# A change to a kernel

A Trainium2 kernel in Tile. Each change is traced through the code before it is run; then its result is given, and at the end why.

## The inputs

From the reference program:

~~~python
D_MODEL = 1024
BATCH = 1
SEQ = 256
DEPTH = 2
HEAD_DIM = 64
ROPE_DIM = HEAD_DIM // 4
ROPE_THETA = 500000.0
N_FOX_HEADS = 8
N_DSA_HEADS = 8
N_MOBA_HEADS = D_MODEL // HEAD_DIM
DSA_KV_RANK = 128
DSA_NOPE_DIM = HEAD_DIM - ROPE_DIM
DSA_V_DIM = HEAD_DIM
N_IDX_HEADS = 4
IDX_DIM = 64
DSA_TOPK_MAX = 256
MOBA_BLOCK = 256
MOBA_TOPB_MAX = 3
D_FF = 2816
CONV_WIDTH = 3
Q_BLOCK = 128
MOBA_Q_CHUNK = 16
EPS = 1e-6
N_EVEN = (DEPTH + 1) // 2
N_ODD = DEPTH // 2
FOX_WIDTH = N_FOX_HEADS * HEAD_DIM
DSA_WIDTH = N_DSA_HEADS * HEAD_DIM
EVEN_SIZES = (FOX_WIDTH, FOX_WIDTH, FOX_WIDTH, N_FOX_HEADS, DSA_WIDTH, DSA_KV_RANK, ROPE_DIM,
              N_IDX_HEADS * IDX_DIM, IDX_DIM, N_IDX_HEADS)
EVEN_IN_DIM = sum(EVEN_SIZES)
ODD_IN_DIM = 3 * N_MOBA_HEADS * HEAD_DIM
DEPTH_2 = 1
CHUNK = 64
QBLK = 128
P_DIM = 256
MLA_HEADS = 8
Q_LORA = 256
KV_LORA = 128
NOPE_D = 64
ROPE_D = 32
V_D = 64
ROPE_THETA_2 = 10000.0
ML_HEADS = 4
ML_HD = 128
ML_W = ML_HEADS * ML_HD
CONV_K = 4
def setup_inputs(seed=0):
    out = dict(first_inputs(seed))
    for name, value in second_inputs(seed + 1).items():
        if name != "x":
            out[name + "_2"] = value
    return out
def setup_inputs(seed=0):
    import zlib
    import numpy as np
    out = dict(_drawn_inputs(seed))
    spreads = {}
    factors = {'g_ckv': 4.686,
     'conv_b': 3.63,
     'q_norm_g_2': 3.416,
     'kv_norm_g_2': 2.883,
     'b_igate_2': 200.0,
     'b_router_group_2': 38.053,
     'b_router_expert_2': 15.023,
     'norm_ple_g_2': 68.219,
     'conv_b_2': 4.767,
     'mh_norm_g_2': 3.902,
     'ml_skip_2': 6.017,
     'norm_ffn_g_2': 3.465}
    for name, (base, spread) in spreads.items():
        noise = np.random.default_rng([zlib.crc32(name.encode()), seed]).standard_normal(out[name].shape)
        drawn = base * np.exp(spread * noise) if base else spread * noise
        out[name] = __import__('jax').numpy.asarray(drawn.astype(out[name].dtype))
    for name, factor in factors.items():
        out[name] = (out[name] * factor).astype(out[name].dtype)
    return out
~~~

## The kernel

This version passes the check below. Parts that the changes do not touch are left out, as marked.

~~~python
import math
from collections import deque
from contextlib import ExitStack
import numpy as np
import concourse.bass as bass
import concourse.tile as tile
from concourse import mybir
from concourse._compat import with_exitstack
F32 = mybir.dt.float32
F32R = mybir.dt.float32r
BF = mybir.dt.bfloat16
I32 = mybir.dt.int32
AF = mybir.ActivationFunctionType
OP = mybir.AluOpType
AX = mybir.AxisListType
PSUM = bass.MemoryType.PSUM
T = 256
D = 1024
KD = 8
# ... lines 20 to 34 left out
MOST = (1, 2, 1)
LEAD = (8.0, 4.0, 4.0)
SLACK = (0.0, 0.0, 0.0)
NXT = 2
HOLD = (1, 1, 0)
ABUF, LATE = 3, 1
# ... lines 41 to 46 stand in the diff
    WINDOW, BUSY = 3.413, 0.375
    TABLES = {"Exp": "e", "Ln": "l", "Silu": "s", "Tanh": "s", "Sin": "s"}
    def __init__(self):
        self.at = dict.fromkeys(("pe", "act", "dve", "pool", "sp", "dma"), 0.0)
        self.log, self.rings, self.gone = {}, {}, set()
        self.last = self.floor = 0.0
        self.table, self.off = "-", False
        self.duty = {}
    def now(self):
        return max(self.at["pe"], self.floor)
    @staticmethod
    def box(ap):
        st, n = ap.ap[0]
        st = max(st, 1)
        lo = ap.offset % st
        hi = lo + sum((c - 1) * abs(x) for x, c in ap.ap[1:]) + 1
        w = mybir.dt.size(ap.dtype)
        return ap.offset // st, ap.offset // st + n, lo * w, hi * w
# ... lines 65 to 67 left out
    def ready(self, ap, write=False, eng=None):
        p, q, lo, hi = self.box(ap)
        r = 0.0
        shared = ap.space == PSUM
        for (a, b, c, d), w, end, late, e in self.log.get(ap.tensor.name, ()):
# ... lines 73 to 75 left out
    def used(self, ap):
        return max((x[3] for x in self.log.get(ap.tensor.name, ())), default=0.0)
    def note(self, ap, write, end, late, eng):
        b = self.box(ap)
# ... lines 80 to 84 left out
    def born(self, key, bufs, ap):
        ring = self.rings.setdefault(key, [])
        if len(ring) >= bufs:
            t = max((x[3] for x in self.log.get(ring[-bufs], ())), default=0.0)
# ... lines 89 to 91 left out
    def cost(self, eng, what, outs, ins, func):
        n = max(self.size(x) for x in outs + ins)
        if eng == "pe":
            n = self.size(outs[0])
            if ins[0].dtype in (F32R, BF):
# ... lines 97 to 103 stand in the diff
            t = self.TABLES.get(func)
            c = (0.027 if ins[0].space == PSUM else 0.045) + n * 0.887e-3 + 0.1 * (len(ins) - 1) + 0.09 * (len(outs) - 1)
            if t and self.table not in t:
                self.table = t[0]
                c += 1.28
            return c
        if eng == "dve":
            mild = what in ("tensor_scalar", "tensor_copy") and all(x.space != PSUM for x in outs + ins)
# ... lines 112 to 114 left out
    def issue(self, eng, what, outs, ins, func=None):
        for x in outs + ins:
# ... lines 117 to 120 left out
        s = max([self.at[eng]] + [self.ready(x, False, eng) for x in ins] + [self.ready(x, True, eng) for x in outs])
        if eng == "sp":
            self.at["sp"] = s + 0.45
            n = math.prod(c for _, c in outs[0].ap) * 4
            end = max(s + 1.2, self.at["dma"]) + n / 2 ** 20 * 2.91
            self.at["dma"] = end
            late = end + 0.5
        else:
            c = self.cost(eng, what, outs, ins, func)
            if eng == "pe":
                w = int(s / self.WINDOW)
                self.duty[w] = self.duty.get(w, 0.0) + c
                if self.duty.get(w - 1, 0.0) < self.BUSY * self.WINDOW:
# ... lines 134 to 136 left out
            self.at[eng] = end
# ... lines 138 to 140 left out
        for x in outs:
            self.note(x, True, end, late, eng)
class Watched:
    PARTS = {"tensor": "pe", "vector": "dve", "scalar": "act", "gpsimd": "pool", "sync": "sp"}
    def __init__(self, real, clock, name=None):
        self.real, self.clock, self.name = real, clock, name
        if name is None:
            for k, v in self.PARTS.items():
                setattr(self, k, Watched(getattr(real, k), clock, v))
    def tile(self, shape, dt, tag, name, bufs):
        t = self.real.tile(shape, dt, tag=tag, name=name, bufs=bufs)
        self.clock.born((self.name, tag), bufs, t)
        return t
    def __getattr__(self, k):
        f = getattr(self.real, k)
        if self.name is None:
            return f
        def call(*a, **kw):
            aps = [x for x in a if isinstance(x, bass.AP)] + [v for n, v in kw.items()
                                                             if isinstance(v, bass.AP) and n != "accum_out"]
            outs = aps[:1] + [kw[n] for n in ("accum_out",) if n in kw]
            self.clock.issue("sp" if k == "dma_start" else self.name, k, outs, aps[1:],
# ... lines 163 to 165 left out
class Weights:
    def __init__(self, nc, pool, slots):
        self.nc, self.pool = nc, pool
        self.free = deque(f"slot{i}" for i in range(slots))
        self.limit = slots
        self.specs, self.tiles, self.tags = [], {}, {}
        self.loaded = 0
        self.units, self.refs, self.taken = [], {}, 0
        self.parted = [0, 0]
# ... lines 175 to 180 stand in the diff
        self.extra = pool.tile([128, SW], F32R, tag="extra", name="extra", bufs=1)
        self.turns = [0, 0]
    def slot(self, load):
# ... lines 184 to 190 stand in the diff
            self.specs[i](t)
            self.tiles[i] = t
            self.loaded += 1
    def get(self, i):
        return self.tiles[i]
    def done(self, i):
        del self.tiles[i]
        self.free.append(self.tags.pop(i))
        self.pump()
    def hold(self, name, shape=(128, SW), dt=F32):
        tag = self.free.popleft()
# ... lines 202 to 205 left out
    def drop(self, *names):
        for n in names:
            self.free.append(self.held.pop(n))
        self.pump()
    def unit(self, *pieces):
        self.units.append(pieces)
        for s, _, _ in pieces:
            self.refs[s] = self.refs.get(s, 0) + 1
        return len(self.units) - 1
    def buffer(self, part, u):
        n = self.ahead + 3 - part
# ... lines 217 to 219 left out
        return self.pool.tile([128, 1024], F32R, tag=("whi", "wlo")[part], name=("wh", "wl")[part] + str(u), bufs=n - 1)
    def lend(self, *tags):
        self.free.extend(tags)
        self.limit += len(tags)
# ... lines 224 to 226 left out
    def high(self, u):
# ... lines 228 to 231 left out
        for s, src, dst in self.units[u]:
            self.nc.scalar.activation(dst(hi), src(self.tiles[s]), AF.Copy)
        self.pairs[u] = hi, None
    def low(self, u):
# ... lines 236 to 240 left out
        for s, src, dst in self.units[u]:
            x, y, z = src(self.tiles[s]), dst(hi).bitcast(F32), dst(lo)
            n = x.shape[1]
            cut = n * (8 - self.eighths) // 8
            if cut:
                self.nc.vector.tensor_tensor(z[:, :cut], x[:, :cut], y[:, :cut], op=OP.subtract)
            if cut < n:
                self.nc.gpsimd.tensor_tensor(z[:, cut:], x[:, cut:], y[:, cut:], op=OP.subtract)
            self.refs[s] -= 1
        self.pairs[u] = hi, lo
        for s in {s for s, _, _ in self.units[u]}:
            if not self.refs[s]:
                self.done(s)
    def prepare(self, clock, upto=None):
        ahead = self.ahead + self.more
        for part, n in ((0, self.taken + ahead + 1), (1, self.taken + ahead)):
            while self.parted[part] <= min(n, len(self.units) - 1):
                k = self.parted[part]
                if upto is None or k > upto:
                    if any(s not in self.tiles for s, _, _ in self.units[k]) or (part and k not in self.pairs):
                        break
                    if max(clock.ready(self.tiles[s]) for s, _, _ in self.units[k]) > clock.now() + EARLY[self.phase]:
                        break
                (self.high, self.low)[part](k)
                self.parted[part] += 1
                if self.once and k != upto:
                    break
    def force(self, part, u):
        while self.parted[part] <= u:
# ... lines 270 to 275 left out
def kc(t, k, c):
    return t[:, :k * c].rearrange("p (k c) -> p k c", k=k)
@with_exitstack
def tile_two_blocks(ctx: ExitStack, tc: tile.TileContext, a: dict, out: bass.AP):
# ... lines 280 to 282 left out
    sb = Watched(ctx.enter_context(tc.tile_pool(name="sb", bufs=1)), clk, "sb")
    ps = Watched(ctx.enter_context(tc.tile_pool(name="ps", bufs=1, space=PSUM)), clk, "ps")
    def st(shape, dt=F32, tag=None, name=None, bufs=1):
        return sb.tile(list(shape), dt, tag=tag or name, name=name or tag, bufs=bufs)
# ... lines 287 to 295 left out
    def mm(o, l, r, start, stop):
        nc.tensor.matmul(o, l, r, start=start, stop=stop, skip_group_check=True)
    def turn(o, x, n=128):
        nc.tensor.transpose(o, x, ident[:n, :n])
    def tt(o, x, y, op=OP.mult, eng=None):
        (eng or nc.vector).tensor_tensor(o, x, y, op=op)
    def ts(o, x, s1, s2, op0, op1=None):
        if op1 is None:
            nc.vector.tensor_scalar(o, x, s1, None, op0=op0)
        else:
            nc.vector.tensor_scalar(o, x, s1, s2, op0=op0, op1=op1)
    def stt(o, x, s, y, op0, op1):
        nc.vector.scalar_tensor_tensor(o, x, s, y, op0=op0, op1=op1)
    def act(o, x, f, **k):
        nc.scalar.activation(o, x, f, **k)
    def flat(ap, *pairs):
        return bass.AP(tensor=ap.tensor, offset=ap.offset, ap=[list(p) for p in pairs])
    NS = 14
    W = Weights(nc, sb, NS)
# ... lines 315 to 318 left out
    def go(g):
        v = g.gi_frame.f_locals
        x = next((v[k] for k in ("kt", "i", "h", "j", "k", "m") if isinstance(v.get(k), int)), "")
        p = PRI[lay[0]].get(f"{g.__name__}{x}", PRI[lay[0]].get(g.__name__, 0))
        n = next((i for i, e in enumerate(side) if e[2] > p), len(side))
# ... lines 324 to 335 left out
    def tick(most=None, lead=None):
        n = 0
        most = most or MOST[lay[0]]
# ... lines 339 to 366 left out
    def claim(*names):
        while True:
            if names[0] == "P" or names[0][0] == "P":
                names = [("P", n) for n in range(len(probs))]
            for n in sorted(names, key=lambda n: freed.get(n, 0.0)):
                if n not in busy and freed.get(n, 0.0) <= clk.now() + SLACK[lay[0]]:
# ... lines 373 to 375 left out
    BK = [("bank", n) for n in range(4)]
    def free(*names):
# ... lines 378 to 380 left out
    def at_misc():
        while clk.used(last_misc[0]) > clk.now() + SLACK[lay[0]]:
            yield LATER
    def await_(name):
        while name not in state:
            pause()
    def drain():
        while side or waiting:
            pause()
    def finish(g):
        while any(e[0] is g for e in side):
            pause()
    def cols(w, *ranges):
        n = sum(c1 - c0 for c0, c1 in ranges)
        def load(t):
            v = kc(t, KD, n)
            o = 0
            for c0, c1 in ranges:
                nc.sync.dma_start(v[:, :, o:o + c1 - c0], w[:, c0:c1].rearrange("(k p) c -> p k c", p=128))
                o += c1 - c0
        return W.slot(load), n
    def mtile(*parts):
        return W.unit(*[(s, lambda t, w=w, c0=c0, n=n: kc(t, KD, w)[:, :, c0:c0 + n],
                         lambda h, o=o, n=n: kc(h, KD, 128)[:, :, o:o + n]) for (s, w), c0, n, o in parts])
    def vtiles(sl, c0):
        s, w = sl
        return [W.unit((s, lambda t, q=q: kc(t, KD, w)[:, 4 * q:4 * q + 4, c0:c0 + 256],
                        lambda h: kc(h, 4, 256))) for q in range(2)]
    def rows2(w, r0):
        def load(t):
            nc.sync.dma_start(kc(t, 2, 1024), w[r0:r0 + 256, :].rearrange("(k p) c -> p k c", p=128))
        return W.slot(load)
    def rowtile(s, j):
        return W.unit((s, lambda t, j=j: t[:, 1024 * j:1024 * j + 1024], lambda h: h[:, :]))
    def raw(*parts):
        def load(t):
            for c0, n, src in parts:
                nc.sync.dma_start(t[:, c0:c0 + n] if len(src.shape) == 2 else kc(t[:, c0:], src.shape[1], src.shape[2]),
                                  src)
        return W.slot(load)
# ... lines 421 to 426 left out
    def ffn_order(ups, down):
        n = 0
        for j in range(NJ):
            ups(j)
            while j > 1 and n < j and j < NJ - 2 - LATE:
                down(n)
                n += 1
        while n < NJ:
            down(n)
            n += 1
    def ffn_units(l):
        wu, wd = a["w_up"][l], a["w_down"][l]
        sl = []
        for i in range(NJ // 2):
            sl.append((cols(wu, (256 * i, 256 * i + 256)), cols(wu, (FF + 256 * i, FF + 256 * i + 256)),
                       rows2(wd, 256 * i)))
        us = [[None] * 3 for _ in range(NJ)]
        def ups(j):
            sg, su, _ = sl[j // 2]
            us[j][0] = mtile((sg, 128 * (j % 2), 128, 0))
# ... lines 447 to 459 left out
    def fox_units(i):
        sq = cols(w0, (256 * i, 256 * i + 256))
        sk = cols(w0, (512 + 256 * i, 768 + 256 * i))
        for j in range(2):
            PL["fqk"].append((mtile((sq, 128 * j, 128, 0)), mtile((sk, 128 * j, 128, 0))))
# ... lines 465 to 467 left out
    for i, g in enumerate(ORDER0):
# ... lines 469 to 478 left out
    PL["wo0"] = dense_units(a["w_out_even"][0], D)
# ... lines 480 to 483 left out
    for i in range(4):
        sq = cols(w1, (256 * i, 256 * i + 256))
        sk = cols(w1, (1024 + 256 * i, 1280 + 256 * i))
        for j in range(2):
            PL["mqk"].append((mtile((sq, 128 * j, 128, 0)), mtile((sk, 128 * j, 128, 0))))
    PL["wo1"] = dense_units(a["w_out_odd"][0], D)
# ... lines 490 to 492 left out
    for g in ORDER:
# ... lines 494 to 500 left out
            qkv = [a[f"w_m{c}_2"][0].rearrange("h d e -> d h e") for c in "qkv"]
            s_ukv2 = raw((0, 1024, a["w_ukv_2"][0]), (1024, 512, qkv[0]), (1536, 512, qkv[1]))
            s_uq2 = raw((0, 1536, a["w_uq_2"][0].rearrange("(k p) c -> p k c", p=128)), (1536, 512, qkv[2]))
        else:
            us, c0 = (PL["xm"], 416) if g == "x" else (PL["z"], 928)
# ... lines 506 to 532 stand in the diff
    ml = W.hold("ml", (128, KD, T), F32R)
    V = W.hold("V")
    aP, aPT, aQ, aR, a1 = (W.hold(n) for n in ("aP", "aPT", "aQ", "aR", "a1"))
    W.limit = NS - 9
    ident = st([128, 128], name="ident")
    nc.gpsimd.memset(ident, 0.0)
    nc.gpsimd.affine_select(ident, ident, pattern=[[-1, 128]], compare_op=OP.not_equal, fill=1.0, base=0,
                            channel_multiplier=1)
    pvec, turns = {}, []
    def load_vecs(vs, name, eng=nc.sync):
        n = sum(r for _, _, r in vs)
        rws = st([128, 128], name=name + "r", tag=("ah", "ah", "al", "al", "c2")[len(turns)], bufs=(ABUF, ABUF, ABUF, ABUF, 2)[len(turns)])
# ... lines 545 to 550 left out
        def go(b):
            turn(b[:, :n], rws[:n, :], n)
# ... lines 553 to 557 left out
    posi = st([128, 4], I32, name="posi")
    for i, nm in enumerate(("positions", "positions_2")):
# ... lines 560 to 587 left out
    identb = st([128, 128], BF, name="identb")
    nc.vector.tensor_copy(identb, ident)
    ones = st([128, 128], name="ones")
    nc.vector.memset(ones, 1.0)
    cmask = st([128, 128], BF, name="cmask")
    nc.vector.memset(cmask, 0.0)
    kmask = st([128, 128], BF, name="kmask")
    nc.vector.memset(kmask, 0.0)
    nc.vector.memset(kmask[0:64, 64:128], NEG)
    smask = st([128, 128], BF, name="smask")
    nc.vector.memset(smask, 0.0)
    nc.gpsimd.affine_select(cmask, cmask, pattern=[[-1, 128]], compare_op=OP.is_ge, fill=NEG, base=0,
                            channel_multiplier=1)
    nc.gpsimd.affine_select(smask, smask, pattern=[[1, 128]], compare_op=OP.is_ge, fill=NEG, base=0,
                            channel_multiplier=-1)
# ... lines 603 to 605 left out
    nc.vector.tensor_copy(P2, ident[:, None, 0:64].to_broadcast([128, 2, 64]))
    E1 = st([128, 2, 64], name="E1")
    nc.vector.memset(E1, 0.0)
    nc.vector.tensor_copy(E1[:, :, 0:16], ident[:, None, 64:80].to_broadcast([128, 2, 16]))
    tri = wideJ[:, 288:544].rearrange("p (a c) -> p a c", a=2)
    nc.gpsimd.memset(tri, 1.0)
    nc.gpsimd.affine_select(tri[:, 0], tri[:, 0], pattern=[[1, 128]], compare_op=OP.is_ge, fill=0.0, base=0,
                            channel_multiplier=-1)
    cum = tri.rearrange("p a c -> p (a c)")
    slots = st([128, 128], name="slots")
    nc.gpsimd.iota(slots, pattern=[[1, 128]], base=1, channel_multiplier=0, allow_small_or_imprecise_dtypes=True)
    prio = st([128, 32], name="prio")
    nc.gpsimd.iota(prio, pattern=[[-1, 32]], base=64, channel_multiplier=0, allow_small_or_imprecise_dtypes=True)
# ... lines 619 to 621 left out
    for i, f in enumerate(list(f1) + list(f2)):
# ... lines 623 to 636 left out
    for sh in (20, 10, 0):
        per = 2 * math.pi * 2 ** sh
        gp.tensor_scalar(nrd, ang, 1.0 / per, MAGIC, op0=OP.mult, op1=OP.add)
        gp.tensor_scalar(nrd, nrd, MAGIC, None, op0=OP.subtract)
        c1 = cut(per, 12)
        c2 = cut(per - c1, 12)
        for part in (c1, c2, per - c1 - c2):
            gp.tensor_scalar(npr, nrd, part, None, op0=OP.mult)
            gp.tensor_tensor(ang, ang, npr, op=OP.subtract)
# ... lines 646 to 656 left out
    def turn_tabs(i):
        b = bank(7)
        for q in range(2):
            for c in range(2):
                turn(b[:, 256 * q + 128 * c:256 * q + 128 * c + 128], wide[:, 2 * i + q, c])
        act(tabs_of[i], halves_of(b), AF.Copy)
    def make_tabs():
        ts(nrd, ang, -1.0, None, OP.mult)
        tt(nrd, nrd, ang, OP.min)
        ts(nrd, nrd, math.pi / 2, None, OP.add)
# ... lines 667 to 669 left out
        for q in range(2):
            for c in range(2):
                wv = wide[:, q, c].rearrange("p (a b e) -> p a b e", a=2, b=8)
# ... lines 673 to 683 left out
    X = st([128, KD, T], name="X")
# ... lines 685 to 687 left out
    rt = st([128, 2], name="rt")
# ... lines 689 to 728 left out
    class Sums:
# ... lines 730 to 732 left out
        def add(self, k, n=2, src=None):
# ... lines 734 to 763 left out
        def done(self):
            self.flush(len(self.left))
            return self.bank[:, 0:2 * self.w].rearrange("p (c w) -> p c w", c=2)
# ... lines 767 to 796 left out
        while n in busy:
# ... lines 798 to 826 left out
    def rope_bank(b, dst, m=128, n=2, p0=0, p1=128, R=None, C=Cr, S=Sr):
        r = yield from claim(("rope", 0), ("rope", 1))
        own = None
        if callable(b):
            own = yield from claim(*BK)
# ... lines 832 to 910 left out
    def out_proj(us, pair_done, mixed):
# ... lines 912 to 921 left out
        own = None
        for u in us[:2]:
            W.pairs[u] = W.take(u, clk)
        W.more = 2 + room
        W.once = ONCE
        while any(left for _, _, left in begun):
            if not own and len(side) <= SIDE[lay[0]] and not waiting and W.parted[1] > us[4 + room]:
                own = next((n for n in BK[2:] if n not in busy and freed.get(n, 0.0) <= clk.now()), None)
# ... lines 930 to 933 left out
            for b, un, left in begun:
                if W.parted[1] <= un[-1]:
                    continue
                ws = [W.pairs[u] for u in un]
# ... lines 938 to 954 left out
        W.more, W.once = 0, False
# ... lines 956 to 960 left out
        e, W.eighths = W.eighths, LASTS
# ... lines 962 to 984 left out
        W.eighths = e
# ... lines 986 to 993 left out
    def ffn(l, us, norm, pair_done, limit_after):
        acc = [bank(i) for i in range(4)]
        ready = {}
        def gate(j, b):
# ... lines 998 to 1008 left out
            ah = st([128, T], F32R, tag="ah", name="ah", bufs=ABUF)
            al = st([128, T], F32R, tag="al", name="al", bufs=ABUF)
# ... lines 1011 to 1022 left out
        def down_part(j, w, m):
            h, l_ = w
            ah, al = ready[j]
# ... lines 1026 to 1182 left out
        log_sigmoid(lfox, x, st([128, 2, 8], name="ge"))
        yield
        yield from fox_rows()
    def fox_rows():
# ... lines 1187 to 1193 left out
        for i in range(4):
            o, sgn = (0, 8.0) if i < 2 else (2, -8.0)
# ... lines 1196 to 1220 left out
    W.eighths = 3
# ... lines 1222 to 1315 left out
    W.eighths = SHARE[2]
# ... lines 1317 to 1384 left out
    W.limit = NS - 9
    W.eighths = SHARE[3]
# ... lines 1387 to 1470 left out
        log_sigmoid(lf, gf, st([128, 2, 4], name="gt"))
# ... lines 1472 to 1517 left out
    def mla(i):
        while i > 1 and ("scored", 2, i - 2) not in state:
            yield LATER
        wq = W.get(s_uq2)[:, 0:1536].rearrange("p (k c) -> p k c", k=2)
# ... lines 1522 to 1581 left out
    def lstm_outputs(j):
# ... lines 1583 to 1596 left out
        tt(rs, rs, d, eng=nc.gpsimd)
# ... lines 1598 to 1615 left out
        tt(ml[:, k], o, mh[:, k].bitcast(F32), OP.subtract)
        for i in range(2):
            state.add(("mixed", 2, 4 + 2 * j + i))
    def gate_tiles(j):
        hs = slice(2 * j, 2 * j + 2)
# ... lines 1621 to 1635 left out
    W.limit = NS
# ... lines 1637 to 1670 left out
    def mixed2():
        moe["lg"] = bank(4)
        moe["hh"] = sb.tile([128, 2, D], F32R, tag="xh", name="hh", bufs=1)
        moe["hl"] = sb.tile([128, 2, D], F32R, tag="xl", name="hl", bufs=1)
    def to_moe(k):
        while k > 2 and ("moe", k - 4) not in state:
# ... lines 1677 to 1679 left out
        if k < KD - 2:
            act(x[:, 0], X[:, k], AF.Identity, scale=col("norm_ffn", k))
        else:
            ts(x[:, 0], X[:, k], col("norm_ffn", k), None, OP.mult)
        ts(x[:, 1], X[:, k + 1], col("norm_ffn", k + 1), None, OP.mult)
# ... lines 1685 to 1690 left out
        for c in range(2):
            for i in range(2):
                turn(p[:, c, 128 * i:128 * i + 128], x[:, i, 128 * c:128 * c + 128])
# ... lines 1694 to 1699 left out
        act(hi, v, AF.Copy)
        tt(lo, v, hi.bitcast(F32), OP.subtract)
# ... lines 1702 to 1710 left out
    cnt = st([128, 2, 32], BF, name="cnt")
    trib = st([128, 2, 128], BF, tag="P2", name="trib")
    nc.gpsimd.tensor_copy(trib, tri)
    place = st([128, 2, 32], name="place")
    def turned_p():
        pv = W.get(s_p)[:, 0:512].rearrange("p (c d) -> p c d", c=2)
        p = halves_of(spare())
        for k in range(2):
            for c in range(2):
                turn(p[:, k, 128 * c:128 * c + 128], pv[:, c, 128 * k:128 * k + 128])
        h = st([128, 2, T], tag="sqb", name="pT")
        act(h, p, AF.Copy)
        W.done(s_p)
        return h
    def embed(m, p):
        b = halves_of(spare())
        w = kc(W.get(s_ple), 2, 1024)
        for i in range(2):
            for k in range(2):
                mm(b[:, i], w[:, k, 128 * (m + i):128 * (m + i) + 128], p[:, k], i + k == 0, k == 1)
        act(PW[:, m:m + 2], b, AF.Copy, scale=0.5)
        if m == 6:
            W.done(s_ple)
# ... lines 1734 to 1743 left out
    total = sums.done()[:, :, 0]
    next(final)
    rsqrt(rt, total, D, 2)
    acc = [halves_of(bank(i)) for i in range(3)]
    def residual(k):
        mm(acc[k // 2][:, k % 2], ident, X[:, k], k % 2 == 0, False)
    for k in range(4):
        residual(k)
# ... lines 1752 to 1757 stand in the diff
    g4 = lg[:, :, 0:4]
    nc.vector.tensor_reduce(gmx, g4, axis=AX.X, op=OP.max)
    tt(og, g4, gmx[:, :, None].to_broadcast([128, 2, 4]), OP.is_equal)
    tt(og, og, prio[:, None, 0:4].to_broadcast([128, 2, 4]))
    nc.vector.tensor_reduce(pm, og, axis=AX.X, op=OP.max)
    tt(og, og, pm[:, :, None].to_broadcast([128, 2, 4]), OP.not_equal)
    stt(el.rearrange("p c (g e) -> p c g e", g=4), og[:, :, :, None].to_broadcast([128, 2, 4, 8]), -1e30,
# ... lines 1765 to 1767 left out
    nc.vector.tensor_copy(two[:, :, 0:2], top[:, :, 0:2])
    for c in range(2):
        nc.vector.match_replace(el2[:, c], two[:, c], el[:, c], -3e38)
    ts(cnt, el2, -2e38, None, OP.is_lt)
    p = bank(7)
# ... lines 1773 to 1791 stand in the diff
        x = XG[g, f0 // 4][:, f0 % 4:f0 % 4 + 2]
        p = halves_of(spare())
        for i in range(2):
            f = slice(128 * (f0 + i), 128 * (f0 + i) + 128)
            for c in range(2):
                mm(p[:, i], hh[:, c, f], DG[g][:, c], i + c == 0, False)
                mm(p[:, i], hl[:, c, f], DG[g][:, c], False, c == 1)
        if f0 % 4:
            act(x, p, AF.Copy)
        else:
            nc.vector.tensor_copy(x, p)
    dispatch(0)
# ... lines 1804 to 1814 stand in the diff
        tt(e4, g4, gmx[:, :, None].to_broadcast([128, 2, 4]), OP.subtract)
        tt(el, el, top[:, :, 0:1].to_broadcast([128, 2, 32]), OP.subtract)
        act(e4, e4, AF.Exp)
        act(el, el, AF.Exp)
        nc.vector.tensor_reduce(gw, e4, axis=AX.X, op=OP.add)
        tt(wr, el, cnt)
        nc.vector.tensor_reduce(es, wr, axis=AX.X, op=OP.add)
        tt(gw, gw, es)
# ... lines 1823 to 1836 stand in the diff
        nc.vector.tensor_scalar(pc[:, :, 0:1], place[:, :, bass.ds(e, 1)], float(base), None, op0=OP.subtract)
        nc.vector.tensor_copy(pc[:, :, 1:2], wr[:, :, bass.ds(e, 1)])
        nc.vector.tensor_copy(pc[:, :, 2:3], rt[:, :, None])
        d = sb.tile([128, 2, 128], F32R, tag="sq", name="od", bufs=1)
        both = sb.tile([128, 2, T], F32R, tag="sqb", name="odt", bufs=1)
        dt, yh = both[:, 0], both[:, 1]
        tt(d, slots[:, None, :].to_broadcast([128, 2, 128]), pc[:, :, 0:1].to_broadcast([128, 2, 128]), OP.is_equal)
        for f in range(KD):
# ... lines 1845 to 1848 left out
            act(xo[:, f], p[:, 0:128], AF.Copy)
        p = bank(7)
        for c in range(2):
            turn(p[:, 128 * c:128 * c + 128], d[:, c].bitcast(F32))
        act(dt, p[:, 0:T], AF.Copy)
        for c in range(2):
            mm(p[:, 256:258], d[:, c].bitcast(F32), pc[:, c, 1:3], False, c == 1)
        ws = st([128, 2], name="ows")
        nc.vector.tensor_copy(ws, p[:, 256:258])
        b = bank(4)
        for n in range(4):
# ... lines 1860 to 1866 stand in the diff
        s = st([128, T], tag="sq", name="osg")
        act(s, b[:, 0:256], AF.Silu, scale=ws[:, 1:2])
        stt(s, s, ws[:, 0:1], b[:, 256:512], OP.mult, OP.mult)
        p = halves_of(bank(7))
        for k in range(2):
            turn(p[:, k, 0:128], s[:, 128 * k:128 * k + 128])
        at = st([128, 2, 128], tag="c2", name="oat", bufs=2)
# ... lines 1874 to 1880 stand in the diff
            o = os[n // 2][:, 256 * (n % 2):256 * (n % 2) + 256]
            yl = sb.tile([128, 256], F32R, tag="sq", name="oyl", bufs=1)
            act(yh, o, AF.Copy)
            tt(yl, o, yh.bitcast(F32), OP.subtract)
            for m in range(2):
# ... lines 1886 to 1916 stand in the diff
        stt(s, s, ws[:, 0:1], b[:, 256:512], OP.mult, OP.mult)
        return s
    def turn_gated(s):
        p = halves_of(spare())
        for k in range(2):
            turn(p[:, k, 0:128], s[:, 128 * k:128 * k + 128])
        at = st([128, 2, 128], tag="c2", name="at", bufs=2)
# ... lines 1924 to 1960 stand in the diff
    gather(0, 4)
    gather(0, 6)
    factors()
    acc.append(halves_of(bank(3)))
    for k in (6, 7):
        residual(k)
    Y = sb.tile([128, 2, D], F32R, tag="X", name="Y", bufs=1)
# ... lines 1968 to 1973 stand in the diff
    sg[0] = gated(0, b, DW[0][1])
    DW[1] = slot_weights(1)
    experts_up(1, 1, b2)
    gather(1, 0)
    at = turn_gated(sg[0])
# ... lines 1979 to 2025 stand in the diff
    W.eighths = 3
    xh = sb.tile([128, KD, T], F32R, tag="xh", name="xh", bufs=1)
    xl = sb.tile([128, KD, T], F32R, tag="xl", name="xl", bufs=1)
    sums = Sums(eng=nc.vector)
    def share(i, ks):
        h, l = W.pairs[gate[i]]
        o = b4[i // 2][:, i % 2]
        for k in ks:
            hv, lv = kc(h, KD, 128)[:, k], kc(l, KD, 128)[:, k]
            mm(o, hv, xh[:, k], k + i % 2 == 0, False)
            mm(o, hv, xl[:, k], False, False)
            mm(o, lv, xh[:, k], False, k == 7)
    def feeds(*ks):
        for k in ks:
            feed(k, col("norm_ple", k), acc[k // 2][:, k % 2])
# ... lines 2041 to 2055 stand in the diff
    W.force(1, gate[1])
    share(0, (1, 3))
    feeds(4, 6)
    share(1, (0, 2, 1, 3))
    feeds(5, 7)
# ... lines 2061 to 2074 left out
    X = st([128, KD, T], tag="X", name="X2")
    rb = st([128, T], tag="c1", name="rbt", bufs=2)
    def finish_tiles(m, n, b):
        while any(e[0] is norm for e in side):
# ... lines 2079 to 2082 left out
        stt(t, t, 1.0, PW[:, m:m + n], OP.add, OP.mult)
        x = X[:, m:m + n]
# ... lines 2085 to 2087 left out
        for i in range(n):
            if m == KD - 4 and i:
                nc.gpsimd.tensor_scalar(t[:, i], x[:, i], col("last", m + i), None, op0=OP.mult)
            elif i or m == KD - 1:
                ts(t[:, i], x[:, i], col("last", m + i), None, OP.mult)
            else:
                act(t[:, i], x[:, i], AF.Identity, scale=col("last", m + i))
        if m < KD - 1:
            yield t
            while "end" in busy:
                yield LATER
        else:
            rsqrt(rt, sums.done()[:, :, 0], D, 2)
# ... lines 2101 to 2103 left out
        for c in range(2):
            for i in range(n):
                f = 128 * (m % 2 + i)
                turn(p[:, c, f:f + 128], t[:, i, 128 * c:128 * c + 128])
    W.taken, W.more = gate[1], 2
# ... lines 2109 to 2123 left out
    o = W.hold("out", (128, 2, D))
    for j in range(2):
        for c in range(2):
            act(o[:, c, 512 * j:512 * j + 256], turned[2 * j][:, c], AF.Identity, scale=rt[:, c:c + 1])
            ts(o[:, c, 512 * j + 256:512 * j + 512], turned[2 * j + 1][:, c], rt[:, c:c + 1], None, OP.mult)
            f = slice(512 * j, 512 * j + 512)
# ... lines 2130 to 2136 left out
def kernel(**inputs):
# ... lines 2138 to 2145 left out
    out = nc.dram_tensor("out_0_dram", (1, T, D), F32, kind="ExternalOutput").ap()
# ... lines 2147 to 2150 left out
~~~

## The check

Each version is built for the chip and then run in the instruction-level simulator with its race detector on. The run must end, and the outputs must be finite and agree with the reference within bounds. A version can fail by a data race, a semaphore race, a deadlock, NaN or inf, wrong values, a read of memory that it has not written, or a refusal by the build. The simulator fills memory that was never written with NaN and refuses most reads of bytes that still belong to an earlier tile. Tile gives a tile its slot at its first write; tiles of one tag take their slots in the order in which the code first writes them, while other ready work may be reordered; a deadlock over slots is found when the kernel is built.

## Change 1, to the kernel above

~~~diff
--- before.py
+++ after.py
@@ -41,6 +41,9 @@
 XX = 0
 LASTS = 0
 ORD = 0, 2, 1, 3, 4, 6, 5, 7
+FIXED, LONG = 8, 8
+UNITS = [(2 * i, 2) for i in range((FIXED + LONG) // 2)] + [(e, 4) for e in range(FIXED + LONG, 32, 4)]
+NU = len(UNITS)
 _DBG = None
 class Clock:
     LATE = {"pe": 0.2, "act": 0.15, "dve": 0.13, "pool": 0.2}
@@ -97,7 +100,7 @@
                 return (max(n, 64) * 0.417e-3 + 0.0023) * (4 if n < 256 and ins[0].dtype == F32R else 1)
             if what == "transpose":
                 return 0.109
-            if self.box(outs[0])[0] >= 64:
+            if self.box(outs[0])[0] >= 32:
                 return 0.03
             return max(0.096, n * 1.667e-3 + 0.0023)
         if eng == "act":
@@ -175,6 +178,7 @@
         self.pairs = {}
         self.ahead, self.more, self.once = 1, 0, False
         self.eighths = 0
+        self.known = 1 << 30
         self.held = {}
         self.phase = 0
         self.places = {}
@@ -184,7 +188,7 @@
         self.specs.append(load)
         return len(self.specs) - 1
     def pump(self):
-        while self.loaded < len(self.specs) and self.free and len(self.tiles) < self.limit:
+        while self.loaded < min(len(self.specs), self.known) and self.free and len(self.tiles) < self.limit:
             i = self.loaded
             self.tags[i] = self.free.popleft()
             t = self.pool.tile([128, SW], F32, tag=self.tags[i], name=f"w{i}", bufs=1)
@@ -506,27 +510,44 @@
             us += dense_units(w2[:, c0 + 128 * len(us):c0 + 128 * len(us) + 256], 256)
     PL["wo2"] = dense_units(a["w_o_2"][0], D)
     wg, wu, wd = (a[n][0] for n in ("w_gate_e_2", "w_up_e_2", "w_down_e_2"))
+    def of_unit(u):
+        return UNITS[u][0], UNITS[u][0] + UNITS[u][1]
     def expert_half(e, q):
         def load(t):
+            n = number(e)
             for i, w in enumerate((wg, wu)):
                 nc.sync.dma_start(t[:, 1024 * i:1024 * i + 1024],
-                                  w[e, 512 * q:512 * q + 512, :].rearrange("(p k) c -> p (k c)", k=4))
-        return W.slot(load)
+                                  w[bass.ds(n, 1), 512 * q:512 * q + 512, :].rearrange("o (p k) c -> p (o k c)", k=4))
+        return later(e, W.slot(load))
+    def expert_down(e):
+        def load(t):
+            n = number(e)
+            nc.sync.dma_start(kc(t, 2, 1024), wd[bass.ds(n, 1), :, :].rearrange("o (k p) c -> p (o k) c", p=128))
+        return later(e, W.slot(load))
+    def number(e):
+        if e < FIXED:
+            return e
+        return nc.real.values_load(numbers[0:1, e:e + 1], engines=(mybir.EngineType.SP,), min_val=0, max_val=31)
+    def later(e, i):
+        if e >= FIXED:
+            W.known = min(W.known, i)
+        return i
     EX, PLE = {}, 5
-    for p in range(17):
-        if p == PLE:
+    for u in range(NU + 1):
+        if u == PLE:
             s_p = raw((0, 512, a["p_2"][0, 0].rearrange("(c p) d -> p c d", p=128)))
             s_ple = rows2(a["w_ple_2"][0], 0)
-        if p == 15:
-            for e in range(2):
-                EX[28 + e, 2] = rows2(wd[28 + e], 0)
-        if p < 16:
+        downs = [e for e in range(*of_unit(u - 1))] if u else []
+        if u == NU - 1:
+            for e in downs:
+                EX[e, 2] = expert_down(e)
+        if u < NU:
             for q in range(2):
-                for e in range(2):
-                    EX[2 * p + e, q] = expert_half(2 * p + e, q)
-        if 0 < p < 15 or p == 16:
-            for e in range(2):
-                EX[2 * p - 2 + e, 2] = rows2(wd[2 * p - 2 + e], 0)
+                for e in range(*of_unit(u)):
+                    EX[e, q] = expert_half(e, q)
+        if u != NU - 1:
+            for e in downs:
+                EX[e, 2] = expert_down(e)
     PL["gate"] = dense_units(a["w_ple_gate_2"][0], D)
     xtok = W.hold("xtok", (128, 2, D + 8))[:, :, 0:D]
     mh = W.hold("mh", (128, KD, T), F32R)
@@ -1752,6 +1773,18 @@
     W.lend("extra", "more0", "more1")
     hh, hl = moe["hh"], moe["hl"]
     dbg("X5", X)
+    ORD_ = 32 - FIXED
+    small = [st([128, 64], tag=n, name=n + "2") for n in ("cmask", "smask", "kmask", "identb")]
+    lens, own, key = (small[0][:ORD_, i:j] for i, j in ((0, 33), (33, 35), (35, 37)))
+    perm, keys = (small[1][:ORD_, i:i + ORD_] for i in (0, 32))
+    caps, over = (small[2][0:1, i:i + 32] for i in (0, 32))
+    plan, numbers = small[3][0:1, 0:32], small[3][0:1, 32:64].bitcast(I32)
+    for i, sgn in enumerate((-1, 1)):
+        nc.gpsimd.iota(own[:, i:i + 1], pattern=[[0, 1]], base=64 - FIXED if sgn < 0 else FIXED, channel_multiplier=sgn,
+                       allow_small_or_imprecise_dtypes=True)
+    nc.gpsimd.memset(caps[:, :FIXED + LONG], 64.0)
+    nc.gpsimd.memset(caps[:, FIXED + LONG:], 32.0)
+    nc.gpsimd.iota(plan, pattern=[[1, 32]], base=0, channel_multiplier=0, allow_small_or_imprecise_dtypes=True)
     W.drop("mh", "ml")
     for c in range(2):
         stt(lg[:, c], moe["lg"][:, 36 * c:36 * c + 36], rt[:, c:c + 1], brt, OP.mult, OP.add)
@@ -1773,19 +1806,59 @@
     mm(p[:, 0:32], trib[:, 0], cnt[:, 0], True, True)
     mm(p[:, 32:64], trib[:, 1], cnt[:, 0], False, False)
     mm(p[:, 32:64], trib[:, 0], cnt[:, 1], False, True)
+    for c in range(2):
+        mm(p[:ORD_, 64:96], trib[:, 1, :ORD_], cnt[:, c], False, c == 1)
+    for c in range(2):
+        mm(p[:ORD_, 96:97], cnt[:, c, FIXED:], trib[:, 1, 0:1], False, c == 1)
     for k in (4, 5):
         residual(k)
     tt(place, p[:, 0:64].rearrange("p (c e) -> p c e", c=2), cnt)
+    nc.vector.tensor_copy(lens, p[:ORD_, 64:97])
     DG, XG = {}, {}
     turns_ = [0, (5, 6, 7)]
     def spare():
         turns_[0] += 1
         return bank(turns_[1][turns_[0] % len(turns_[1])])
+    def ranks():
+        stt(keys, lens[:, FIXED:32], 32.0, prio[:ORD_, FIXED:32], OP.mult, OP.add)
+        stt(key[:, 0:1], lens[:, 32:33], 32.0, own[:, 0:1], OP.mult, OP.add)
+        ts(keys, keys, key[:, 0:1], None, OP.is_ge)
+        nc.vector.tensor_reduce(key[:, 1:2], keys, axis=AX.X, op=OP.add)
+        ts(perm, slots[:ORD_, :ORD_], key[:, 1:2], None, OP.is_equal)
+    def order_of_use():
+        p = spare()
+        mm(p[0:1, 0:ORD_], own[:, 1:2], perm, True, True)
+        mm(p[0:1, ORD_:2 * ORD_], lens[:, 32:33], perm, False, True)
+        nc.vector.tensor_copy(plan[:, FIXED:32], p[0:1, 0:ORD_])
+        nc.vector.tensor_copy(numbers, plan)
+        W.known = 1 << 30
+        nc.vector.tensor_copy(over[:, :FIXED], lens[0:1, :FIXED])
+        nc.vector.tensor_copy(over[:, FIXED:32], p[0:1, ORD_:2 * ORD_])
+        tt(over, over, caps, OP.subtract)
+        nc.vector.tensor_reduce(most, over, axis=AX.X, op=OP.max)
+        ts(most, most, 0.0, None, OP.max)
+        nc.vector.tensor_copy(mosti, most)
+    def in_order(x):
+        t = st([ORD_, T], tag="c2", name="xo", bufs=2)
+        p = spare()
+        for c in range(2):
+            turn(p[:ORD_, 128 * c:128 * c + 128], x[:, c, FIXED:32])
+        act(t, p[:ORD_, 0:T], AF.Copy)
+        for c in range(2):
+            mm(p[:, 256 + ORD_ * c:256 + ORD_ * c + ORD_], t[:, 128 * c:128 * c + 128], perm, False, True)
+        nc.vector.tensor_copy(x[:, :, FIXED:32], p[:, 256:256 + 2 * ORD_].rearrange("p (c e) -> p c e", c=2))
     def dispatch(g):
-        d = st([128, 2, 4, 64], F32R, tag=("sq", "sqa")[g % 2], name="disp")
-        tt(d, slots[:, None, None, 0:64].to_broadcast([128, 2, 4, 64]),
-           place[:, :, 4 * g:4 * g + 4, None].to_broadcast([128, 2, 4, 64]), OP.is_equal)
-        DG[g] = d.rearrange("p c e s -> p c (e s)")
+        d = st([128, 2, T], F32R, tag=("sq", "sqa")[g % 2], name="disp")
+        for i in range(2):
+            e, n = UNITS[2 * g + i]
+            if i and n == UNITS[2 * g][1]:
+                break
+            k = n * (2 if n == UNITS[2 * g + 1][1] else 1)
+            w = 128 // n
+            tt(d[:, :, 128 * i:128 * i + k * w].rearrange("p c (e s) -> p c e s", e=k),
+               slots[:, None, None, 0:w].to_broadcast([128, 2, k, w]),
+               place[:, :, e:e + k, None].to_broadcast([128, 2, k, w]), OP.is_equal)
+        DG[g] = d
     def gather(g, f0):
         if f0 % 4 == 0:
             XG[g, f0 // 4] = st([128, 4, T], tag="whi", name="xg", bufs=W.ahead + 2)
@@ -1804,11 +1877,12 @@
     next(final, None)
     gather(0, 0)
     gather(0, 2)
+    ranks()
     e4 = st([128, 2, 4], name="e4")
     gw = st([128, 2], name="gw")
     es = st([128, 2], name="es")
     wr = st([128, 2, 32], name="wr")
-    wq = st([128, 2, 16, 3], name="wq")
+    wq = st([128, 2, NU, 5], name="wq")
     most = st([1, 1], name="most")
     mosti = st([1, 1], I32, name="mosti")
     def factors():
@@ -1823,14 +1897,16 @@
         nc.vector.reciprocal(gw, gw)
         tt(gw, gw, rt)
         tt(wr, wr, gw[:, :, None].to_broadcast([128, 2, 32]))
-        nc.vector.tensor_copy(wq[:, :, :, 0:2], wr.rearrange("p c (q e) -> p c q e", e=2))
-        nc.vector.tensor_copy(wq[:, :, :, 2:3], rt[:, :, None, None].to_broadcast([128, 2, 16, 1]))
-        p = spare()
-        for c in range(2):
-            mm(p[0:1, 0:32], trib[:, 1, 0:1], cnt[:, c], c == 0, c == 1)
-        nc.vector.tensor_reduce(most, p[0:1, 0:32], axis=AX.X, op=OP.max)
-        nc.vector.tensor_copy(mosti, most)
+        nc.vector.tensor_copy(wq[:, :, :, 4:5], rt[:, :, None, None].to_broadcast([128, 2, NU, 1]))
+        n = FIXED // 2
+        nc.vector.tensor_copy(wq[:, :, 0:n, 2:4], wr[:, :, 0:FIXED].rearrange("p c (q e) -> p c q e", e=2))
+    def factors_in_order():
+        in_order(wr)
+        n, m = FIXED // 2, (FIXED + LONG) // 2
+        nc.vector.tensor_copy(wq[:, :, n:m, 2:4], wr[:, :, FIXED:FIXED + LONG].rearrange("p c (q e) -> p c q e", e=2))
+        nc.vector.tensor_copy(wq[:, :, m:NU, 0:4], wr[:, :, FIXED + LONG:32].rearrange("p c (q e) -> p c q e", e=4))
     def one_expert(e, base):
+        no = nc.real.values_load(numbers[0:1, bass.ds(e, 1)], engines=(mybir.EngineType.SP,), min_val=0, max_val=31)
         xo, wv = (sb.tile([128, D], F32, tag="wlo", name=f"ox{i}", bufs=W.ahead + 1) for i in range(2))
         xo = xo.rearrange("p (k s) -> p k s", k=KD)
         pc = st([128, 2, 3], name="pc")
@@ -1860,7 +1936,7 @@
             v = kc(wv, 2, 512)
             for i, w in enumerate((wg, wu)):
                 nc.sync.dma_start(v[:, :, 256 * i:256 * i + 256],
-                                  w[bass.ds(e, 1), 512 * (n // 2):512 * (n // 2) + 512, :].rearrange(
+                                  w[bass.ds(no, 1), 512 * (n // 2):512 * (n // 2) + 512, :].rearrange(
                                       "o (p k) c -> p (o k) c", k=4)[:, 2 * (n % 2):2 * (n % 2) + 2])
             for k in range(2):
                 mm(b, xo[:, 2 * n + k], v[:, k], n + k == 0, n + k == 4)
@@ -1874,7 +1950,7 @@
         act(at, p[:, :, 0:128], AF.Copy)
         os = [bank(5), bank(6)]
         for k in range(2):
-            nc.sync.dma_start(wv, wd[bass.ds(e, 1), 128 * k:128 * k + 128, :].rearrange("o p c -> p (o c)"))
+            nc.sync.dma_start(wv, wd[bass.ds(no, 1), 128 * k:128 * k + 128, :].rearrange("o p c -> p (o c)"))
             for n in range(2):
                 mm(os[n], at[:, k], wv[:, 512 * n:512 * n + 512], k == 0, k == 1)
         for n in range(4):
@@ -1886,31 +1962,35 @@
                 c = slice(128 * m, 128 * m + 128)
                 mm(acc[n][:, m], yh[:, c], dt, False, False)
                 mm(acc[n][:, m], yl[:, c], dt, False, False)
-    def slot_weights(q):
-        d = DG[q // 2]
-        s0 = 128 * (q % 2)
+    def slot_weights(u):
+        d = DG[u // 2]
+        s0 = 128 * (u % 2)
+        n = UNITS[u][1]
+        w = 128 // n
         p = spare()
         for c in range(2):
             turn(p[:, 128 * c:128 * c + 128], d[:, c, s0:s0 + 128].bitcast(F32))
         for c in range(2):
-            mm(p[:, 256:259], d[:, c, s0:s0 + 128].bitcast(F32), wq[:, c, q], False, c == 1)
-        dt = st([128, T], F32R, tag=("ah", "al")[q % 2], name="dt", bufs=ABUF)
+            mm(p[:, 256:257 + n], d[:, c, s0:s0 + 128].bitcast(F32), wq[:, c, u, 4 - n:5], False, c == 1)
+        dt = st([128, T], F32R, tag=("ah", "al")[u % 2], name="dt", bufs=ABUF)
         act(dt, p[:, 0:T], AF.Copy)
         ws = st([128, 2], name="ws", bufs=2)
-        nc.vector.tensor_copy(ws[:, 1:2], p[:, 258:259])
-        for e in range(2):
-            nc.vector.tensor_copy(ws[64 * e:64 * e + 64, 0:1], p[64 * e:64 * e + 64, 256 + e:257 + e])
+        nc.vector.tensor_copy(ws[:, 1:2], p[:, 256 + n:257 + n])
+        for e in range(n):
+            nc.vector.tensor_copy(ws[w * e:w * e + w, 0:1], p[w * e:w * e + w, 256 + e:257 + e])
         return dt, ws
-    def experts_up(q, half, b):
-        x = XG[q // 2, half]
-        w = [W.get(EX[2 * q + e, half])[:, 0:2048].rearrange("p (i k c) -> p k i c", i=2, k=4) for e in range(2)]
+    def experts_up(u, half, b):
+        x = XG[u // 2, half]
+        es = range(*of_unit(u))
+        v = 128 // len(es)
+        w = [W.get(EX[e, half])[:, 0:2048].rearrange("p (i k c) -> p k i c", i=2, k=4) for e in es]
         o = b.rearrange("p (i c) -> p i c", i=2)
         for k in range(4):
-            for e in range(2):
-                s0 = 128 * (q % 2) + 64 * e
-                mm(o[64 * e:64 * e + 64], x[:, k, s0:s0 + 64], w[e][:, k], half + k == 0, half + k == 4)
-        for e in range(2):
-            W.done(EX[2 * q + e, half])
+            for i in range(len(es)):
+                s0 = 128 * (u % 2) + v * i
+                mm(o[v * i:v * i + v], x[:, k, s0:s0 + v], w[i][:, k], half + k == 0, half + k == 4)
+        for e in es:
+            W.done(EX[e, half])
     def gated(q, b, ws):
         s = st([128, T], tag="c1", name="sg", bufs=2)
         act(s, b[:, 0:256], AF.Silu, scale=ws[:, 1:2])
@@ -1924,37 +2004,40 @@
         act(at, p[:, :, 0:128], AF.Copy)
         return at
     YS = {}
-    def experts_down(q, at):
-        YS[q] = yh, yl = Y[:, q % 2], st([128, D], F32R, tag="wlo", name="yl", bufs=W.ahead + 1)
-        w = [kc(W.get(EX[2 * q + e, 2]), 2, 1024) for e in range(2)]
+    def experts_down(u, at):
+        YS[u] = yh, yl = Y[:, u % 2], st([128, D], F32R, tag="wlo", name="yl", bufs=W.ahead + 1)
+        es = range(*of_unit(u))
+        v = 128 // len(es)
+        w = [kc(W.get(EX[e, 2]), 2, 1024) for e in es]
         os = spare(), spare()
         for n, o in enumerate(os):
             for k in range(2):
-                for e in range(2):
-                    r = slice(64 * e, 64 * e + 64)
-                    mm(o[r], at[:, k, r], w[e][:, k, 512 * n:512 * n + 512], k == 0, k == 1)
+                for i in range(len(es)):
+                    r = slice(v * i, v * i + v)
+                    mm(o[r], at[:, k, r], w[i][:, k, 512 * n:512 * n + 512], k == 0, k == 1)
         for n, o in enumerate(os):
             s0 = slice(512 * n, 512 * n + 512)
             act(yh[:, s0], o, AF.Copy)
             tt(yl[:, s0], o, yh[:, s0].bitcast(F32), OP.subtract)
-        for e in range(2):
-            W.done(EX[2 * q + e, 2])
+        for e in es:
+            W.done(EX[e, 2])
     def combine(q, m0=0, m1=KD):
         yh, yl = YS[q]
         for m in range(m0, m1):
             c = slice(128 * m, 128 * m + 128)
             o = acc[m // 2][:, m % 2]
             mm(o, yh[:, c], DW[q][0], False, False)
-            mm(o, yl[:, c], DW[q][0], False, q == 15)
+            mm(o, yl[:, c], DW[q][0], False, q == NU - 1)
     DW = {}
     sg = {}
     def overflow():
         longest = nc.values_load(mosti, min_val=0, max_val=T)
         clk.off = True
-        with tc.If(longest > 64):
-            with tc.For_i(0, 32, 1) as e:
-                for base in (64, 192):
-                    one_expert(e, base)
+        with tc.If(longest > 0):
+            for e0, e1, bases in ((0, FIXED + LONG, (64, 192)), (FIXED + LONG, 32, (32, 160))):
+                with tc.For_i(e0, e1, 1) as e:
+                    for base in bases:
+                        one_expert(e, base)
         clk.off = False
     b = bank(4)
     experts_up(0, 0, b)
@@ -1968,6 +2051,7 @@
     experts_up(0, 1, b)
     b2 = bank(5)
     turns_[1] = 6, 7
+    order_of_use()
     DW[0] = slot_weights(0)
     experts_up(1, 0, b2)
     dispatch(1)
@@ -1979,47 +2063,49 @@
     sg[1] = gated(1, b2, DW[1][1])
     turns_[1] = 5, 6, 7
     gather(1, 2)
+    in_order(place)
     experts_down(0, at)
     gather(1, 4)
     gather(1, 6)
+    factors_in_order()
     combine(0)
     overflow()
-    for q in range(2, 15):
-        if q % 2 == 0 and q < 14:
-            dispatch(q // 2 + 1)
+    for u in range(2, NU - 1):
+        if u % 2 == 0 and u < NU - 2:
+            dispatch(u // 2 + 1)
         b = bank(4)
-        if q == PLE:
+        if u == PLE:
             W.limit -= 1
-        at = turn_gated(sg[q - 1])
-        experts_up(q, 0, b)
-        experts_up(q, 1, b)
-        if q == PLE:
+        at = turn_gated(sg[u - 1])
+        experts_up(u, 0, b)
+        experts_up(u, 1, b)
+        if u == PLE:
             PW = W.hold("PW", (128, KD, T))
             p = turned_p()
-        if PLE < q < PLE + 5:
-            embed(2 * (q - PLE - 1), p)
-        if q > 2:
-            sg[q] = gated(q, b, DW[q][1])
-        if q < 14:
-            gather(q // 2 + 1, 4 * (q % 2))
-        experts_down(q - 1, at)
-        if q == 2:
+        if PLE < u < PLE + 5:
+            embed(2 * (u - PLE - 1), p)
+        if u > 2:
+            sg[u] = gated(u, b, DW[u][1])
+        if u < NU - 2:
+            gather(u // 2 + 1, 4 * (u % 2))
+        experts_down(u - 1, at)
+        if u == 2:
             DW[2] = slot_weights(2)
             sg[2] = gated(2, b, DW[2][1])
-        DW[q + 1] = slot_weights(q + 1)
-        if q > 2:
-            combine(q - 2, 0, 4)
-        if q < 14:
-            gather(q // 2 + 1, 4 * (q % 2) + 2)
-        if q > 2:
-            combine(q - 2, 4, 8)
-    at = turn_gated(sg[14])
-    combine(13)
-    experts_down(14, at)
+        DW[u + 1] = slot_weights(u + 1)
+        if u > 2:
+            combine(u - 2, 0, 4)
+        if u < NU - 2:
+            gather(u // 2 + 1, 4 * (u % 2) + 2)
+        if u > 2:
+            combine(u - 2, 4, 8)
+    at = turn_gated(sg[NU - 2])
+    combine(NU - 3)
+    experts_down(NU - 2, at)
     b = bank(4)
-    experts_up(15, 0, b)
-    experts_up(15, 1, b)
-    combine(14)
+    experts_up(NU - 1, 0, b)
+    experts_up(NU - 1, 1, b)
+    combine(NU - 2)
     gate = PL["gate"]
     for i in range(2, KD):
         W.places[gate[i]] = W.hold(f"gate{i}", (128, 2, 1024), F32R)
@@ -2041,15 +2127,15 @@
     def cast(i):
         W.force(0, gate[i])
         W.force(1, gate[i])
-    sg[15] = gated(15, b, DW[15][1])
-    at = turn_gated(sg[15])
-    experts_down(15, at)
+    sg[NU - 1] = gated(NU - 1, b, DW[NU - 1][1])
+    at = turn_gated(sg[NU - 1])
+    experts_down(NU - 1, at)
     b4 = [halves_of(bank(4))]
-    combine(15, 0, 4)
+    combine(NU - 1, 0, 4)
     W.force(0, gate[0])
     feeds(0, 2)
     W.force(1, gate[0])
-    combine(15, 4, 8)
+    combine(NU - 1, 4, 8)
     share(0, (0, 2))
     feeds(1, 3)
     W.force(0, gate[1])
~~~

### Trace

1. Hunks in order.
 - Constants: `UNITS` holds (0,2)…(14,2), then (16,4), (20,4), (24,4), (28,4); `NU` = 12.
 - Clock cost: matmuls starting at partition 32 are also counted cheap. This only steers the schedule.
 - `W.known` gates `pump`.
 - Loaders: expert number by register for e >= 8. Slot order follows units.
 - Setup: `small` reuses tags cmask, smask, kmask, identb; iotas and memsets fill `own`, `caps`, `plan`.
 - Bank 7: two new groups at columns 64:97 on 24 partitions, copied to `lens`.
 - `ranks`, `order_of_use`, `in_order`; `dispatch` takes mixed widths.
 - `wq` becomes [128,2,12,5]; `factors` is split.
 - `one_expert` reads `no` from `numbers`.
 - `slot_weights`, `experts_up`, `experts_down` take 2 or 4 experts; overflow has two loops.
 - The main sequence calls the new helpers; the loop runs u = 2..10; the tail uses `NU - 1`.

2. Can a loader run before `numbers` exists? `slot` only appends to `specs`. `later` sets `known` to the index of EX[8,0], and `pump` stops at `min(len(self.specs), self.known)`. The first units' halves lie below that index. `order_of_use` writes `numbers` and then lifts `known`; the next `W.done` pumps. The loader order is right.

3. Does FIFO loading match consumption? For u = 4 the order is halves of 4, then downs of 3; the loop consumes `experts_up(4, ·)`, then `experts_down(3)`. For u = 11, downs of 10 come first, then halves of 11, as in the tail. u = 12 gives downs of 11. A four-wide half needs four tiles live at once, against 14 slots plus three lent. The six `gate` holds now stand beside four downs rather than two. The complete list of held slots is not printed, but 17 less `PW` and eight loads leaves eight. Nothing printed contradicts that.

4. DMA shapes: w[ds(n,1), 512 rows, 256] as `"o (p k) c -> p (o k c)"` gives [128, 1024], the target width. The down load gives [128, 2, 1024]. Both match. Many SP register loads are added; the Trainium skill does not say how many registers a sequencer has, so this stays a small risk. The dynamic read `numbers[0:1, bass.ds(e, 1)]` is another.

5. Small tiles: [128,64] fp32 is 256 bytes, equal to [128,128] bf16. Columns 0:33, 33:35, 35:37 and 0:24, 32:56 are disjoint. `own` columns are 56-p and 8+p, written by iota. No printed later line reads the old masks.

6. The added groups in bank 7. `mm(p[:, 0:32], ..., True, True)` writes 128 partitions, so it clears the bits of all four quadrants. Columns 64:96 and 96:97 then start with clear bits: c = 0 overwrites, c = 1 adds. `trib[:, 1]` is all ones, so row p holds all 32 counts and column 32 holds the count of expert 8+p. Correct.

7. `ranks`: key = 32·count + 64 - e on both sides (`prio` is 64 - j; `own` is 56 - p with e = 8 + p). The tie terms span 24 < 32, so keys are distinct. The number of keys >= own is 1..24, and `slots` starts at 1, so `perm` is a permutation. Values stay below 2^24.

8. `order_of_use`: both outputs are on p[0:1]. The first has start True and clears quadrant 0 of the bank; the second, at 24:48, finds clear bits. Both are read at partition 0 only. `plan` 0..7 stays identity. `over` subtracts 64 or 32, and the bases (64, 192) and (32, 160) cover 256 tokens. This closes.

9. `in_order(x)`: first `turn(p[:ORD_, 128 * c:128 * c + 128], x[:, c, FIXED:32])`, an output of 24 partitions. Then `mm(p[:, 256 + ORD_ * c:...], t[...], perm, False, True)`, an output of 128 partitions at columns 256:280 and 280:304 with start False. Who clears the bits there? The skill's PSUM page states that a clearing write clears the 2 KiB bank only on the 32-partition quadrants its output touches, and that a write without it adds wherever the bit is set. The transposes touch partitions 0-23, so quadrant 0 alone. Quadrants 1, 2 and 3 keep whatever the bank's last user left.

10. Which bank, and what was left? Count `spare`: gather(0,0), (0,2), (0,4), (0,6) are 1-4. With (6, 7): `order_of_use` 5 → bank 7; `slot_weights(0)` 6 → bank 6; `slot_weights(1)` 7 → bank 7; `gather(1, 0)` 8 → bank 6; `turn_gated(sg[0])` 9 → bank 7. With (5, 6, 7): `gather(1, 2)` 10 → index 1, bank 6; `in_order(place)` 11 → index 2, bank 7. The last user of bank 7 is `turn_gated`, whose second half transposes into `p[:, 1, 0:128]`, columns 256:384 on all 128 partitions. By the same page an fp32 transpose sets its bits. So columns 256:304 on partitions 32-127 hold gated activations with their bits set.

11. Could another line clear them? `in_order` has no other matmul, the ScalarE copy does not change bits, and a new tile on the bank changes none. `slot_weights` uses the same start-False idiom, but its transposes write all 128 partitions, so it is sound where `in_order` is not.

12. Effect: `nc.vector.tensor_copy(x[:, :, FIXED:32], p[:, 256:304]...)` gives place + old activation for three quarters of each 128-token half. `dispatch(2)` at u = 2 compares it with integer `slots` by `is_equal`; a non-integer matches none. Zeros become fractions and real places are lost, so those tokens lose their experts 8..31. `in_order(wr)` has the same form and adds old values to the weights. Everything is finite.

13. Remaining places. `dispatch`: g = 3 takes k = 4, w = 64; g = 4 takes k = 8, w = 32; groups 0 and 1 use only experts 0-7 and precede the reorder. `wq[..., 4 - n:5]` gives 3 or 5 columns, matching `257 + n`. Outputs at 0, 32, 64, 96 are legal column tiles, each starting in its own quadrant. Each `spare` tile is consumed before its bank returns.

14. Weighing: the stale bits in `in_order` occur on every schedule, since same-bank order follows the tiles. They give finite wrong sums with no error of their own. A refusal over register loads is only possible; a checker that counts the accumulate as a read of the earlier tile would report a stale read instead. Wrong values is the forecast.

Verdict before the run: it gives wrong values (chance of passing: 14 in 100).

### Result

The version read memory that it had not written, or went out of bounds.

~~~text
RuntimeError: Attempt to read data for psum tensor bank7_9389 (id: 292) accessed memory that's potentially conflicting with
  - bank7_9370 (line 154, id: 290)
~~~

## Trying a fix

Steps 9 and 10 found this: the read of `bank7_9389` fits the accumulate in `in_order`, and `bank7_9370` fits the earlier tile of `turn_gated`; step 14 foresaw the stale read. The first matmul must clear the bits of all four quadrants.

~~~diff
--- before.py
+++ after.py
@@ -1846,5 +1846,5 @@
         act(t, p[:ORD_, 0:T], AF.Copy)
         for c in range(2):
-            mm(p[:, 256 + ORD_ * c:256 + ORD_ * c + ORD_], t[:, 128 * c:128 * c + 128], perm, False, True)
+            mm(p[:, 256 + ORD_ * c:256 + ORD_ * c + ORD_], t[:, 128 * c:128 * c + 128], perm, c == 0, c == 1)
         nc.vector.tensor_copy(x[:, :, FIXED:32], p[:, 256:256 + 2 * ORD_].rearrange("p (c e) -> p c e", c=2))
     def dispatch(g):
~~~

With c = 0 the matmul covers 128 partitions and clears the whole bank's bits; c = 1 then overwrites its own 24 columns. The transposed data is safe, because both matmuls need `t`, which the copy has already filled. Both calls of `in_order` are mended. What remains is a fault hidden behind this stop, in the dynamic expert loads, the four-wide units or the overflow loops. Passing is clearly more likely than not. Chance of passing: 80 in 100.

The patched version passed the check.

The run confirms that `c == 0` as start ends the refused read and that the values agree; the patched version was not run on a chip. It cures the fault and gives up nothing of the change. "The first matmul must clear the bits of all four quadrants" asks too much: the transposes had cleared quadrant 0, so only quadrants 1 to 3 needed it.

## Why change 1 failed

The PSUM page of the Trainium skill decides the case: clearing covers the bank times the quadrants written, and a matmul without start adds where the bit is set. Before the change `in_order` did not exist, and the printed start-False group of `one_expert` followed transposes that wrote all 128 partitions. By that page a trn2 chip would add the old activations to `place` silently (not run).

The trace in hindsight. Steps 9 to 11 hold and reached the cause. Step 14 went wrong in turning it into a verdict. It said the stale bits give "finite wrong sums with no error of their own" and left the stale read to "a checker that counts the accumulate as a read of the earlier tile". That treats the chip's behaviour as the checker's. The check's description says that the simulator refuses most reads of bytes that still belong to an earlier tile, and an accumulation onto an earlier tile's set bits is such a read. It comes before any value can be compared.

Step 12's account of lost experts describes a chip or an unguarded run, and no run shows it. It also claims too much. For `place`, each of the columns 256:304 holds the activations of one slot of expert 0, and a slot that got no token holds 0, so adding it changes nothing. Not every token on partitions 32 to 127 need lose its experts 8 to 31. Step 3 speaks of "eight loads" beside the `gate` holds, but both `experts_up(NU - 1, ...)` calls precede the holds, so of the expert tiles only the four downs of the last unit remain; the other four would have to be loads of the gate weights, which the step does not say. The patched version passed, so the slots do suffice, but that count stays unexplained. The register loads and the dynamic read of `numbers`, which step 4 held as small risks, passed the check too.

To carry over. When a reused PSUM bank gets a group without start, compare the quadrants of the writes that clear with those of the group: a 24-partition transpose clears only quadrant 0 of the four that a 128-partition matmul writes. In this checker, accumulating onto an earlier tile's set bits is a refused read before it is a wrong value.
